# A change to a kernel

A Trainium2 kernel in Tile. Each change is traced through the code before it is run; then its result is given, and at the end why.

## The inputs

From the reference program:

~~~python
D_MODEL = 2048
BATCH = 1
SEQ = 256
DEPTH = 1
DEC_BATCH = 8
DEC_SEQ = 16
PAST_LEN = 128
CHUNK = 64
N_HEADS = 8
HEAD_DIM = 128
ATT_W = N_HEADS * HEAD_DIM
D_CONV = D_MODEL // 2
CONV_W = 31
FFN_CONV_W = 3
D_FF = 5632
Q_BLOCK = 128
EPS = 1e-6
NEG_INF = -1e30
N_IN = 2 * D_CONV + 3 * ATT_W + N_HEADS + 2 * D_MODEL
kernel_name = "hybrid_conformer_fox_streaming_step"
_drawn_inputs = setup_inputs
def setup_inputs(seed: int = 0) -> dict:
    key = jax.random.key(seed)
    ks = jax.random.split(key, 32)
    f32 = jnp.float32
    nrm = lambda k, shape, s: (jax.random.normal(k, shape, f32) * s)
    b_forget = (jnp.linspace(1.0, 6.0, N_HEADS, dtype=f32)[None, :]
                + nrm(ks[7], (DEPTH, N_HEADS), 0.1))
    return {
        "x_prompt": nrm(ks[0], (BATCH, SEQ, D_MODEL), 1.0),
        "x_sample": nrm(ks[1], (DEC_BATCH, DEC_SEQ, D_MODEL), 1.0),
        "cache_k": nrm(ks[2], (DEPTH, DEC_BATCH, PAST_LEN, N_HEADS, HEAD_DIM), 1.0),
        "cache_v": nrm(ks[3], (DEPTH, DEC_BATCH, PAST_LEN, N_HEADS, HEAD_DIM), 1.0),
        "cache_logf": jax.nn.log_sigmoid(b_forget[:, None, None, :]
                                          + nrm(ks[4], (DEPTH, DEC_BATCH, PAST_LEN, N_HEADS), 1.0)),
        "state_conv": nrm(ks[5], (DEPTH, DEC_BATCH, CONV_W - 1, D_CONV), 0.5),
        "state_ffn": nrm(ks[6], (DEPTH, DEC_BATCH, FFN_CONV_W - 1, D_FF), 1.0),
        "norm_mix_g": 1.0 + nrm(ks[8], (DEPTH, D_MODEL), 0.05),
        "w_in": nrm(ks[9], (DEPTH, D_MODEL, N_IN), D_MODEL ** -0.5),
        "b_forget": b_forget,
        "conv_dw_w": nrm(ks[10], (DEPTH, CONV_W, D_CONV), CONV_W ** -0.5),
        "conv_dw_b": nrm(ks[11], (DEPTH, D_CONV), 0.02),
        "conv_ln_g": 1.0 + nrm(ks[12], (DEPTH, D_CONV), 0.05),
        "conv_ln_b": nrm(ks[13], (DEPTH, D_CONV), 0.02),
        "conv_pw_out": nrm(ks[14], (DEPTH, D_CONV, D_MODEL), D_CONV ** -0.5),
        "q_norm_g": 1.0 + nrm(ks[15], (DEPTH, HEAD_DIM), 0.05),
        "k_norm_g": 1.0 + nrm(ks[16], (DEPTH, HEAD_DIM), 0.05),
        "w_att_out": nrm(ks[17], (DEPTH, ATT_W, D_MODEL), ATT_W ** -0.5),
        "w_out": nrm(ks[18], (DEPTH, D_MODEL, D_MODEL), D_MODEL ** -0.5),
        "norm_ffn_g": 1.0 + nrm(ks[19], (DEPTH, D_MODEL), 0.05),
        "w_up": nrm(ks[20], (DEPTH, D_MODEL, 2 * D_FF), D_MODEL ** -0.5),
        "ffn_dw_w": nrm(ks[21], (DEPTH, FFN_CONV_W, D_FF), FFN_CONV_W ** -0.5),
        "ffn_dw_b": nrm(ks[22], (DEPTH, D_FF), 0.02),
        "w_down": nrm(ks[23], (DEPTH, D_FF, D_MODEL), D_FF ** -0.5),
    }
def setup_inputs(seed=0):
    import zlib
    import numpy as np
    out = dict(_drawn_inputs(seed))
    spreads = {}
    factors = {'conv_dw_b': 3.81,
     'conv_ln_g': 2.827,
     'conv_ln_b': 7.848,
     'q_norm_g': 7.641,
     'ffn_dw_b': 5.864}
    for name, (base, spread) in spreads.items():
        noise = np.random.default_rng([zlib.crc32(name.encode()), seed]).standard_normal(out[name].shape)
        drawn = base * np.exp(spread * noise) if base else spread * noise
        out[name] = __import__('jax').numpy.asarray(drawn.astype(out[name].dtype))
    for name, factor in factors.items():
        out[name] = (out[name] * factor).astype(out[name].dtype)
    return out
~~~

## The kernel

This version passes the check below. Parts that the changes do not touch are left out, as marked.

~~~python
from contextlib import ExitStack
import concourse.bass as bass
import concourse.tile as tile
from concourse import mybir
from concourse.masks import make_identity
from concourse._compat import with_exitstack
F32 = mybir.dt.float32
F32R = mybir.dt.float32r
AF = mybir.ActivationFunctionType
ALU = mybir.AluOpType
PSUM = bass.MemoryType.PSUM
ENG = mybir.EngineType
P = 128
DM = 2048
NT = 384
NTT = 3
H = 8
DC = 1024
CW = 31
DFF = 5632
EPS = 1e-6
# ... lines 22 to 29 stand in the diff
TURN_AHEAD, PAIR_AHEAD = 100, 100
LAST_SUMS, SQ_WAIT = 8, 0
EARLY = 4
R_FFN, R_DWB, R_LNG, R_LNB, R_FDB, R_QG, R_N = 0, 16, 24, 32, 40, 84, 85
WARM, FILL = 5, 2
class Planner:
    LAND, INSIDE, SYNC, LEAD, TURNS = 2.2, 5.0, 0.15, 60.0, 10
    def __init__(self, nc, log):
        self.log = log
        fn = nc.python_module().functions[0]
        self.ins = {x.name: x for b in fn.blocks for x in b.instructions}
        self.names = log["names"]
        self.at = {n: i for i, n in enumerate(self.names)}
        self.where, self.ring = {}, {}
        for s in fn.allocations:
            for m in getattr(s, "memorylocations", ()):
# ... lines 46 to 59 left out
        return all(a.memref in self.where for a in (x.ins[0], x.outs[0]))
# ... lines 61 to 95 left out
    def graph(self):
        N = len(self.names)
        succ = [set() for _ in range(N)]
        for n, after in self.log["edges"].items():
# ... lines 100 to 114 left out
        for i, n in enumerate(self.names):
            if n not in self.ins:
                continue
            for a in self.aps(self.ins[n]):
                key = self.ins[n].engine, a.memref
                if str(a.memref).startswith("bank") and key[0] != ENG.PE:
                    if last.get(key, i) != i:
                        fixed.append((last[key], i))
                    last[key] = i
# ... lines 124 to 130 left out
        tiles = sorted(users, key=lambda m: users[m][0])
        live, newest = [], {}
        for m in tiles:
# ... lines 134 to 137 left out
            lo, hi = self.where[m]
            keep = []
            for o in live:
                a, b = self.where[o]
                if a < hi and lo < b:
# ... lines 143 to 146 left out
                    if not (lo <= a and b <= hi):
# ... lines 148 to 152 left out
        setup = max(i for i, n in enumerate(self.names) if n in self.ins and "RegisterMove" in type(self.ins[n]).__name__)
        for i, n in enumerate(self.names):
# ... lines 155 to 169 left out
    def order(self):
# ... lines 171 to 186 left out
        for turn in range(self.TURNS):
# ... lines 188 to 195 left out
            if turn < self.TURNS - 1:
                end = {}
                for i in sorted((i for i in range(N) if eng[i] not in (None, ENG.PE)), key=lambda i: -due[i]):
# ... lines 199 to 205 left out
        ready, held, late = [0.0] * N, 0.0, 0.0
# ... lines 207 to 225 left out
        left = N
        while left:
# ... lines 228 to 236 left out
            i = min(can, key=lambda i: (due[i], i))
# ... lines 238 to 243 left out
            left -= 1
            if dma[i]:
                wire = max(wire, s + cost[i]) + self.size(ins[i])
                done = max(wire, s + cost[i]) + self.land(ins[i])
            for j in list(succ[i]) + list(behind[i]):
                if j in behind[i]:
                    r = s + cost[i]
                else:
                    r = done if dma[i] else s + cost[i] + (self.SYNC if eng[i] and eng[j] and eng[i] != eng[j] else -tail[i])
# ... lines 253 to 272 left out
def hybrid_step(
# ... lines 274 to 277 left out
    norm_mix_g, w_in, b_forget, conv_dw_w, conv_dw_b, conv_ln_g, conv_ln_b,
    conv_pw_out, q_norm_g, k_norm_g, w_att_out, w_out,
# ... lines 280 to 282 left out
):
    nc = tc.nc
    def pool(name, side="left", bufs=1, space=None):
# ... lines 286 to 294 left out
    rp, close_rp = pool("raw", side="right")
# ... lines 296 to 321 left out
    def f(ap):
        return ap.bitcast(F32)
    mm = nc.tensor.matmul
    tr = nc.tensor.transpose
    tt = nc.vector.tensor_tensor
    stt = nc.vector.scalar_tensor_tensor
    ts = nc.vector.tensor_scalar
    p_x0, close_x0 = pool("x0", side="left")
# ... lines 330 to 355 left out
    def newton_rsqrt(r, s, m):
        queued(nc.scalar.activation(s, m, AF.Sqrt), in_first())
        nc.vector.reciprocal(r, s)
        tt(s, r, r, op=ALU.mult)
        tt(s, s, m, op=ALU.mult)
        ts(s, s, -0.5, 1.5, op0=ALU.mult, op1=ALU.add)
        tt(r, r, s, op=ALU.mult)
# ... lines 363 to 367 left out
    def stream_tile():
        made[0] += bool(banks)
        i = made[0] % 4 if banks else 0
        if i < 3:
            return rp.tile([P, 2, 512], F32, tag="raw", bufs=3, name="raw")
        return res["raw"]
    def fetch_row(raw, srcs, k):
        for s in srcs:
            queued(nc.sync.dma_start(raw[:, k, :s.shape[-1]], s[:, k, :]))
    def fetch(srcs):
        raw = stream_tile()
        o = 0
        for s in srcs:
            n = s.shape[-1]
            queued(nc.sync.dma_start(raw[:, :, o:o + n], s), len(plan) >= v_last)
            o += n
        return raw, o
    extra, turns, wide = [], [0], [0]
    pair_raws, pair = {}, {}
    def split_tiles():
        if banks and wide[0]:
            wide[0] += 1
            if wide[0] % 4 == 1:
                return res["wide"]()
        if extra and len(plan) > after_glu + 2:
            turns[0] += 1
            if turns[0] % 4 == 0:
                return [extra[0].tile([P, 2, 512], F32R, tag=tag, bufs=1, name=tag) for tag in ("hi", "lo")]
        if pair.get("wide"):
            turns[0] += 1
            if turns[0] % 4 == 0:
                return pair["wide"]()
        return [wp.tile([P, 2, 512], F32R, tag=tag, bufs=3, name=tag) for tag in ("hi", "lo")]
    def split_rows(hi, lo, raw, o, k):
        first = in_first()
        queued(nc.scalar.copy(hi[:, k, :o], raw[:, k, :o]), first)
        queued(tt(lo[:, k, :o], raw[:, k, :o], f(hi[:, k, :o]), op=ALU.subtract), first)
    def split(raw, o):
        hi, lo = split_tiles()
        split_rows(hi, lo, raw, o, slice(0, 2))
        return hi, lo
    def planned(w, k0, cols, nk, *more):
        for k in range(k0, k0 + nk, 2):
            for cl in (cols,) + more:
                plan.append([w[0, k * P:(k + 2) * P, c:c + n].rearrange("(k p) n -> p k n", p=P) for c, n in cl])
# ... lines 413 to 418 left out
    GA_COLS = [[(O_GA + 512 * g, 512)] for g in range(4)]
    GB_COLS = [[(O_GB + 512 * g, 512)] for g in range(4)]
    N_COLS = [[(512 * g, 512)] for g in range(4)]
# ... lines 422 to 425 left out
    WINO = tuple(range(1, 11))
    UP_STEPS = [(0, ('A', 'B', 'C')), (1, ('A', 'B', 'C')), (2, ('A', 'B', 'C')), (3, ('A', 'B', 'C')), (4, ('A', 'B', 'C')), (5, ('A', 'B', 'C')), (6, ('A', 'B', 'C')), (7, ('A', 'B', 'C', (3, 4), (2, 5), (0, 1), (6, 7)))]
    ABC = ('A', 'B', 'C')
    SEEDED = (1, 2, 3)
    UP_TURNS = ((0, 0, 12), (1, 0, 4), (0, 12, 4), (1, 4, 12))
    AO_STEPS = UP_STEPS[:3] + [(3, ('A', 'B', 'C', (0, 1), (2, 3)))]
    def planned_pair(w, left, right, steps=UP_STEPS):
        def two(k, cols):
            (c, n), = cols
            return w[0, k * P:(k + 2) * P, c:c + n].rearrange("(k p) n -> p k n", p=P)
        for i, kinds in steps:
            for kind in kinds:
                plan.append(("S", kind, i, two(2 * i, left), two(2 * i, right)))
    planned(w_in, 0, V_COLS[0], 16, V_COLS[2])
    planned_pair(w_in, *Q_COLS)
# ... lines 441 to 451 stand in the diff
    planned(w_out, 0, N_COLS[3], 16)
    for what, g, *only in FFN_PLAN:
        if what == "up" and g in WINO:
            gc, uc = (slice(cols[0][0], cols[0][0] + 512) for cols in up_cols(g))
            def two(k, cs):
                return [w_up[0, k * P:(k + 2) * P, cs].rearrange("(k p) n -> p k n", p=P)]
            for i, kinds in UP_STEPS:
                if kinds == "A":
                    plan.append(two(2 * i, gc))
                else:
                    plan.append(("Q", i, kinds, two(2 * i, gc), two(2 * i, uc)))
        elif what == "up":
            for j, k0, nk in UP_TURNS:
                planned(w_up, k0, up_cols(g)[j], nk)
        else:
            for n in only[0] if only else range(4):
                planned(w_down, 4 * g[0], N_COLS[n], 4 * len(g))
# ... lines 469 to 473 left out
    later = []
    x_left = list(range(4, 16, 2))
    def after(units, fn):
        later.append([units, fn])
    def ahead(n):
        while plan and len(ready) < n:
            with tc.high_priority(offset=SPLIT_AHEAD):
                if x_left and (len(plan) - v_last) in range(3, 14, 2):
                    load_x(x_left.pop(0), 2)
                ready.append(operand(plan.pop(0)))
    def pair_raw():
        made[1] += 1
        i = made[1] % 4
        if i < 3:
            return stream_tile()
# ... lines 489 to 495 stand in the diff
                queued(nc.sync.dma_start(raw[:], src), len(plan) >= v_last)
        return pair_raws[key]
    def operand(e):
        if isinstance(e, list):
            return split(*fetch(e))
        _, kind, i, left, right = e
        if kind not in ABC:
            a, b = kind
            return split(pair["t"](a, b + 1, b - a), 512)
        rg, ru = load_pair(e)
        if kind == "B":
            nxt = [x for x in plan[:4] if isinstance(x, tuple) and x[1] == "A"]
            if nxt:
                load_pair(nxt[0])
            t = pair["t"](i, i + 1)[:, 0]
            for out, a, b in ((rg[:, 0], ru[:, 0], rg[:, 0]), (ru[:, 0], ru[:, 0], ru[:, 1]),
                              (t, ru[:, 1], rg[:, 0]), (rg[:, 1], rg[:, 1], t)):
                queued(tt(out, a, b, op=ALU.subtract), in_first())
        return split(ru if kind == "B" else rg, 512)
    def grouped(tiles):
        def get(k):
            t = tiles[k // 4]
            return t[:, 0, k % 4, :], t[:, 1, k % 4, :]
        return get
# ... lines 520 to 527 left out
    def gemm(jobs, sides=(), wide=False):
        for js in jobs:
            js = js if isinstance(js, tuple) else (js,)
            for j in js:
                nb = 4 if j["kind"] == "A" else NTT
                j["banks"] = [(held_tile if i == 2 and (wide or j is not js[0]) else acc_tile)() for i in range(nb)]
                j["ps"] = [b[1] for b in j["banks"]]
            for j, k in [(j, k + i) for k in range(0, js[0]["nk"], 2) for j in js for i in range(2)]:
                nb, n, nk, ps = len(j["ps"]), j["n"], j["nk"], j["ps"]
                kk = k % 2
                if kk == 0:
                    ahead(2 if len(plan) > v_last + 3 else 3)
                    hi, lo = ready.pop(0)
                ah, al = j["act"](k)
                st, sp = k == 0, k == nk - 1
                for m in range(nb):
                    s = slice(m * P, (m + 1) * P)
                    if j["kind"] == "A":
                        o = ps[m][:, :NT]
                        mm(o, hi[:, kk, s], ah, start=st, stop=False)
                        mm(o, hi[:, kk, s], al, start=False, stop=False)
                        mm(o, lo[:, kk, s], ah, start=False, stop=sp)
                    else:
                        o = ps[m][:, :n]
                        mm(o, ah[:, s], hi[:, kk, :n], start=st, stop=False)
                        mm(o, ah[:, s], lo[:, kk, :n], start=False, stop=False)
                        mm(o, al[:, s], hi[:, kk, :n], start=False, stop=sp)
                if sp:
                    with tc.high_priority(offset=EVAC_AHEAD):
                        for m in range(nb):
                            j["evac"](m, ps[m])
                            give(j["banks"][m])
                    if "post" in j:
                        j["post"]()
                    if "done" in j:
                        j["done"]()
                tick(sides)
    def seven(tok, summed, evac, order=UP_STEPS):
        kinds = [(k, i) for i, ks in order for k in ks]
        steps = []
        for k, i in kinds:
            if k == "A":
                steps.append([(0, tok(2 * i, 2), "g"), (1, tok(2 * i + 1, 2), "g"), (1, tok(2 * i + 1, 0), 2), (0, tok(2 * i, 0), 1)])
            elif k == "B":
                steps.append([(0, summed(2, i), 7), (0, tok(2 * i, 2), "u"), (1, summed(3, i), 3), (1, summed(4, i), "u")])
            elif k == "C":
                steps.append([(0, summed(0, i), 5), (1, tok(2 * i + 1, 1), 4)])
            else:
                steps.append([(kk, summed(1, i), 1) for kk, i in enumerate(k)])
        cut = max(j for j, (k, i) in enumerate(kinds) if k == "A") + 1
        uses = {}
        for j, step in enumerate(steps):
            for n, (kk, act, b) in enumerate(step):
                uses.setdefault(b, []).append((j, n))
        head = max(u for u in uses[1] if u[0] < cut)
        ps = {b: (held_tile if b in ("g", 2, 7) else acc_tile)() for b in ("g", 2, 7, "u", 3, 5, 4, 1)}
        for j, step in enumerate(steps):
            ahead(4)
            h, l = ready.pop(0)
            for n, (kk, (ah, al), b) in enumerate(step):
                o, more = ps[b][1][:], b == 1 and j >= cut
                start, stop = (j, n) == uses[b][0], (j, n) in (uses[b][-1], head)
                mm(o, ah, h[:, kk, :], start=start, stop=False, skip_group_check=more)
                mm(o, ah, l[:, kk, :], start=False, stop=False, skip_group_check=more)
                mm(o, al, h[:, kk, :], start=False, stop=stop, skip_group_check=more)
            with tc.high_priority(offset=PAIR_AHEAD):
                if j == head[0]:
                    evac("head", ps[1][1])
                for b in ("g", 2, 7, "u", 3, 4, 5, 1):
                    if uses[b][-1][0] == j:
                        evac(b, ps[b][1])
                        give(ps[b])
            for _ in range(len(step) // 2):
                tick(())
    def pair_rows(dst, scale=None):
        def rows(t, side):
            return dst[:, t, 512 * side:512 * side + 512]
        def put(ps, t, side):
            if scale is None:
                nc.scalar.copy(rows(t, side), ps[:])
            else:
                queued(nc.scalar.activation(rows(t, side), ps[:], AF.Identity, scale=scale[:, t:t + 1]), in_first())
        def add(ps, t, side, base):
            if scale is None:
                tt(rows(t, side), ps[:], rows(t, base), op=ALU.add)
            else:
                queued(stt(rows(t, side), ps[:], scale[:, t:t + 1], rows(t, base), op0=ALU.mult, op1=ALU.add), in_first())
        def ev(b, ps):
            if b in ("head", "g", 7, "u", 3):
                put(ps, *{"head": (0, 0), "g": (2, 0), 7: (1, 1), "u": (2, 1), 3: (0, 1)}[b])
            elif b == 2:
                add(ps, 0, 0, 0)
            elif b == 4:
                add(ps, 1, 0, 1)
            else:
                if b == 1:
                    add(ps, 1, 0, 0)
                add(ps, 0, 1, 1)
                add(ps, 1, 1, 1)
        return ev
# ... lines 628 to 632 left out
    def quarters(x, n=0):
        return flat(x)[:, 1536 * n:1536 * n + 1536].rearrange("p (a m t j) -> p a m t j", a=4, m=4, t=NTT)
# ... lines 635 to 645 left out
    def flat(x):
        x = x[:]
        return x.rearrange("p t n -> p (t n)") if len(x.shape) == 3 else x.rearrange("p a m n -> p (a m n)")
# ... lines 649 to 653 left out
    def job(kind, nk, act, evac, n=512, done=None):
        d = dict(kind=kind, nk=nk, act=act, evac=evac, n=n)
        if done is not None:
            d["done"] = done
        return d
    hT = [gp.tile([P, 2, 4, NT], F32R, tag=f"G{g}", name=f"hT{g}") for g in range(4)]
# ... lines 660 to 663 left out
    def x_chunk(c):
# ... lines 665 to 668 left out
        hi, lo = hT[c // 4][:, 0, c % 4, :], hT[c // 4][:, 1, c % 4, :]
        with tc.high_priority(offset=EVAC_AHEAD):
            queued(nc.scalar.activation(hi, ps[:, :NT], AF.Identity, scale=g))
            queued(stt(lo, ps[:, :NT], g, f(hi), op0=ALU.mult, op1=ALU.subtract))
# ... lines 673 to 676 left out
    def x_sums():
        while late_x:
# ... lines 679 to 681 left out
            nc.scalar.activation(xf[:, c % 4], ps[:, :NT], AF.Identity, scale=gm[:, c:c + 1])
            if c == 15:
                after(LAST_SUMS, lambda: token_sums(xf, qt[:].rearrange("p t n -> p (t n)")[:, 0:1280].rearrange(
                    "p (s k i) -> p s k i", s=5, k=2), sums[3], kept))
            elif c % 4 == 3:
                tm = kt[:].rearrange("p t n -> p (t n)")[:, 1280 * h:1280 * h + 1280]
                token_sums(xf, tm.rearrange("p (s k i) -> p s k i", s=5, k=2), sums[n])
    def token_sums(xf, tm, out, first=lambda d: None):
        x = xf.rearrange("p (k c) (t i) -> p k c t i", c=2, t=NTT)
        first(tt(tm[:, 0], x[:, :, 0, 1], x[:, :, 1, 1], op=ALU.add))
        tt(tm[:, 1], tm[:, 0], x[:, :, 0, 0], op=ALU.subtract)
        first(tt(tm[:, 2], x[:, :, 0, 1], x[:, :, 0, 0], op=ALU.subtract))
        tt(tm[:, 3], x[:, :, 1, 0], tm[:, 1], op=ALU.subtract)
        first(tt(tm[:, 4], x[:, :, 0, 2], x[:, :, 1, 2], op=ALU.add))
        nc.scalar.copy(out[:, 0], tm)
        tt(out[:, 1], tm, f(out[:, 0]), op=ALU.subtract)
# ... lines 698 to 700 left out
    with tc.manual_schedule(engines={ENG.SP, ENG.Activation, ENG.DVE}):
# ... lines 702 to 719 left out
        hi, lo = split_tiles()
        split_rows(hi, lo, first, V_COLS[0][0][1], slice(0, 1))
        x_chunk(0)
        warm_up(FILL)
        split_rows(hi, lo, first, V_COLS[0][0][1], slice(1, 2))
        x_chunk(1)
        ready.append((hi, lo))
# ... lines 727 to 729 left out
    def diagonals(dg, r):
        for t in range(NTT):
            ts(dg[:, t, :], ident[:], r[:, t:t + 1], None, op0=ALU.mult)
        return dg
    def over_partitions(dg, dst):
# ... lines 735 to 737 left out
        nc.scalar.copy(dst, ps[:, :NT])
    p_t, close_t = pool("attT", side="right")
    attT = p_t.tile([P, H, NT], F32, tag="T", name="attT")
# ... lines 741 to 784 left out
    def small_columns():
# ... lines 786 to 788 left out
        ts(qgs[:], col[:, R_QG:R_QG + 1], float(P) ** -0.5, None, op0=ALU.mult)
    def first_norm():
# ... lines 791 to 814 left out
        def pair_t(a, b, step=1):
# ... lines 816 to 819 left out
        pair["raw"] = lambda: p_pr.tile([P, 2, 512], F32, tag="raw3", bufs=1, name="raw")
        pair["wide"] = lambda: [p_pr.tile([P, 2, 512], F32R, tag=tag, bufs=1, name=tag) for tag in ("hi", "lo")]
        mt = p_qkv.tile([P, NTT], F32, name="mt")
        with tc.high_priority(offset=EVAC_AHEAD):
# ... lines 824 to 852 left out
    ha = grouped(hT)
# ... lines 854 to 861 left out
    stt(e[:].rearrange("p a b -> p (a b)"), z[:].rearrange("p a b -> p (a b)"), -1.0,
        z[:].rearrange("p a b -> p (a b)"), op0=ALU.mult, op1=ALU.max)
# ... lines 864 to 866 left out
    tt(e[:], e[:], r[:], op=ALU.mult)
    tt(s2[:], e[:], e[:], op=ALU.mult)
    ts(pl[:], s2[:], 1.0 / 17.0, None, op0=ALU.mult)
    fl = lambda t: t[:].rearrange("p a b -> p (a b)")
    for n in (15, 13, 11, 9, 7, 5, 3):
        stt(fl(pl), fl(pl), 1.0 / n, fl(s2), op0=ALU.add, op1=ALU.mult)
    stt(fl(pl), fl(pl), 1.0, fl(e), op0=ALU.add, op1=ALU.mult)
    ts(z[:], z[:], 0.0, None, op0=ALU.min)
    stt(fl(lg), fl(pl), -2.0, fl(z), op0=ALU.mult, op1=ALU.add)
# ... lines 876 to 891 left out
    def bias_rows():
        for _ in range(14):
            yield
        for i in range(2):
# ... lines 896 to 898 left out
            with tc.high_priority(offset=EVAC_AHEAD):
                nc.vector.tensor_copy(cw[:, i * 124:(i + 1) * 124], ps[:, :124])
                nc.vector.tensor_copy(fw[:, i * 66:(i + 1) * 66], ps[:, 128:128 + 66])
            yield
# ... lines 903 to 906 left out
        with tc.high_priority(offset=EVAC_AHEAD):
            nc.scalar.activation(crow[:, :2 * P], ps[:H, :2 * P], AF.Copy, scale=-1.0)
        yield
        ps = misc_tile()
        mm(ps[:H, :P], lg[:, 2, :], bm[:], start=True, stop=True)
        with tc.high_priority(offset=EVAC_AHEAD):
            nc.scalar.activation(crow[:, 2 * P:], ps[:H, :P], AF.Copy, scale=-1.0)
        yield
# ... lines 915 to 917 left out
        with tc.high_priority(offset=EVAC_AHEAD):
            nc.scalar.copy(drow[:], ps[:64, :P])
        nc.sync.dma_start(c_dr[:], crow[:])
        nc.sync.dma_start(d_dr[:], drow[:])
    def head_rsqrt(a):
        ssf = ssq[:, a].rearrange("p t h -> p (t h)")
        ts(ssf, ssf, 1.0 / P, EPS, op0=ALU.mult, op1=ALU.add)
        return rsqrt(ssf, [P, NTT * H], p_qkv, f"rq{a}")[:].rearrange("p (t h) -> p t h", t=NTT)
    def tokens_of_x(c, t):
        return tuple(x[:, t * P:(t + 1) * P] for x in ha(c))
    def summed_x(n, kp):
        return tuple(sums[kp // 2][:, i, n, kp % 2, :] for i in range(2))
# ... lines 930 to 934 left out
    def scaled(dst, n, r):
        for t in range(NTT):
            x = dst[:, t, 512 * n:512 * (n + 1)].rearrange("p (h d) -> p h d", h=4)
            tt(x, x, r[:, t, 4 * n:4 * n + 4].unsqueeze(2).to_broadcast([P, 4, P]), op=ALU.mult)
    seven(tokens_of_x, summed_x, pair_rows(qt, rs1))
    pair["wide"] = False
# ... lines 941 to 947 left out
    kT = flat(qt).rearrange("p (h x) -> p h x", h=H)
# ... lines 949 to 952 left out
    gemm([tok_job(kt, 512 * i, 512, 0) for i in range(2)], [late_columns(), bias_rows()], wide=True)
    close_b()
    rk = head_rsqrt(0)
    for n in range(2):
        scaled(kt, n, rk)
        for t in range(NTT):
            x = kt[:, t, 512 * n:512 * (n + 1)].rearrange("p (h d) -> p h d", h=4)
            tt(x, x, kg[:].unsqueeze(1).to_broadcast([P, 4, P]), op=ALU.mult)
# ... lines 961 to 964 left out
    gemm([v_jobs[1]])
# ... lines 966 to 968 left out
    pair["close"]()
    p_cs, close_cs = pool("convs")
    ut = p_cs.tile([P, 8, NT], F32, tag="ut", bufs=1, name="ut")
# ... lines 972 to 1012 left out
    def head_scores(d):
# ... lines 1014 to 1035 left out
        for i, (sp_, o, n) in enumerate(segs):
# ... lines 1037 to 1039 left out
            ts(mx[:, 3 + i:4 + i], mx[:, i:i + 1], -1.0, None, op0=ALU.mult)
# ... lines 1041 to 1044 left out
    def head_probs(d):
# ... lines 1046 to 1048 left out
        for i, o in enumerate((0, 1, 2, 4)):
            tr(ps[:, i * P:(i + 1) * P], pr[:, o * P:(o + 1) * P], ident[:])
        nc.scalar.copy(pT[:].rearrange("p a b -> p (a b)"), ps[:])
# ... lines 1052 to 1068 left out
        on = p_att.tile([P, P], F32, tag="on", bufs=2, name="on")
# ... lines 1070 to 1076 left out
    def attention():
        at = {}
        for d in heads:
            for off, step in ((1, head_operands), (4, head_scores), (8, head_probs), (12, head_last)):
                at[ATT_FIRST + 6 * d["h"] + off] = step, d
        at[ATT_FIRST + 6 * H + 4] = head_scores, dict(h=H)
        for t in range(max(at) + 1):
            if t in at:
                step, d = at[t]
                with tc.high_priority(offset=ATT_AHEAD):
                    step(d)
                if step is head_scores and d["h"] + 2 < H:
                    load_k(d["h"] + 2)
                if step is head_probs and d["h"] + 2 < H:
                    load_b(d["h"] + 2)
                if step is head_probs and 0 < d["h"] < H - 1:
                    load_v(d["h"] + 1)
            yield
    def glu_evac(g):
        cs = slice(256 * g, 256 * g + 256)
        spare = flat(kt)[:, g % 2 * 1536:g % 2 * 1536 + 1536]
        tb, ft = (spare[:, 768 * i:768 * i + 768].rearrange("p (a m t j) -> p a m t j", a=4, m=2, t=NTT) for i in range(2))
        def ev(t, ps):
            u = ut[:, 2 * g:2 * g + 2, :].rearrange("p m n -> p (m n)").rearrange("p (t n) -> p t n", t=NTT)
            sg = p_att.tile([P, 256], F32, tag="sgb", bufs=2, name="sgb")
            nc.scalar.activation(sg[:], ps[:, 0:256], AF.Sigmoid, scale=rs1[:, t:t + 1])
            stt(u[:, t, :], ps[:, 256:512], rs1[:, t:t + 1], sg[:], op0=ALU.mult, op1=ALU.mult)
# ... lines 1104 to 1114 left out
            nc.scalar.copy(by_quarter(ut[:, 2 * g:2 * g + 2]), ft.rearrange("p a m t j -> p a (m t) j"))
        return ev
    sm = p_cs.tile([P, NT], F32, name="sm")
    sc = p_cs.tile([P, 8, 32], F32, name="sc")
    nc.gpsimd.memset(sc[:], 0.0)
    p_cs.tile([P, 8], F32, name="align")
    def conv():
# ... lines 1122 to 1129 left out
        def fill(c):
            ext = exts[c] = p_cs.tile([P, 24, 46], F32, tag="ext", bufs=2, name="ext")
            nc.vector.transpose(ext[:, 16:24, 0:32], sc[:])
            u3 = ut[:, c, :].rearrange("p (a t) -> p a t", t=16)
            nc.scalar.copy(ext[:, :, 30:46], u3)
            nc.gpsimd.memset(ext[:, 0, 0:30], 0.0)
            nc.gpsimd.memset(ext[:, 1, 0:14], 0.0)
            nc.scalar.copy(ext[:, 1:16, 14:30], u3[:, 0:15, :])
            nc.scalar.copy(ext[:, 2:16, 0:14], u3[:, 0:14, 2:16])
        def tap(c, w):
            v = exts[c][:, :, w:w + 16]
            o = ut[:, c, :].rearrange("p (a t) -> p a t", t=16)
            wc = cw[:, w * 8 + c:w * 8 + c + 1]
            if w == 0:
                ts(o, v, wc, col[:, R_DWB + c:R_DWB + c + 1], op0=ALU.mult, op1=ALU.add)
            else:
                stt(o, v, wc, o, op0=ALU.mult, op1=ALU.add)
            if w == CW - 1:
                if c == 1:
                    nc.gpsimd.tensor_tensor(sm[:], ut[:, 0, :], ut[:, 1, :], op=ALU.add)
                elif c > 1:
                    nc.gpsimd.tensor_tensor(sm[:], sm[:], ut[:, c, :], op=ALU.add)
        for t in range(-CONV_FIRST, 7 * CONV_LAG + CW):
            for c in range(8):
                w = t - c * CONV_LAG
                if w == -16:
                    load_state(c)
                elif w == -1:
                    fill(c)
                elif 0 <= w < CW:
                    tap(c, w)
            yield
    conv_steps = conv()
    extra.append(p_att)
    load_k(0)
    load_b(0)
    load_v(0)
    load_k(1)
    load_b(1)
    load_v(1)
    att_steps = attention()
    gemm([job("B", 16, ha, glu_evac(g)) for g in range(4)], [att_steps, conv_steps])
    drain(att_steps)
    p_att.tile([P, 24], F32, name="align")
    close_att()
    close_qkv()
    p_hl, close_hl = pool("attHL")
    aHL = [p_hl.tile([P, 2, 4, NT], F32R, tag=f"a{i}", bufs=1, name=f"aHL{i}") for i in range(2)]
    asum = [p_hl.tile([P, 2, 4, NT], F32R, tag="z0", bufs=1, name="asum0")]
    p_z, close_z = pool("z")
    asum.append(p_z.tile([P, 2, 4, NT], F32R, tag="z1", bufs=1, name="asum1"))
    zt = []
    p_sg, close_sg = pool("sig", side="right")
    sgA = p_sg.tile([P, NTT, DM], F32, name="sgA")
    sgB = p_sg.tile([P, NTT, DM], F32, name="sgB")
    for h in range(H):
        hi, lo = aHL[h // 4][:, 0, h % 4, :], aHL[h // 4][:, 1, h % 4, :]
        nc.scalar.copy(hi, attT[:, h, :])
        tt(lo, attT[:, h, :], f(hi), op=ALU.subtract)
    asum = [flat(x)[:, 0:2560].rearrange("p (x s k i) -> p x s k i", x=2, s=5, k=2) for x in asum]
    for n in range(2):
        token_sums(attT[:, 4 * n:4 * n + 4], sgB[:, n, 0:1280].rearrange("p (s k i) -> p s k i", s=5, k=2), asum[n])
    pairT = flat(p_t.tile([P, 2, 4, NT], F32R, tag="T", bufs=1, name="pairT"))
    wide_pair = lambda: [pairT[:, 1024 * i:1024 * i + 1024].rearrange("p (k n) -> p k n", k=2) for i in range(2)]
    pair["raw"] = lambda: sgA[:, 2, 1024:2048].rearrange("p (k n) -> p k n", k=2)
    pair["t"] = lambda a, b, step=1: sgA[:, a // 2, 1024 + 512 * (a % 2):1024 + 512 * (b - a // 2 * 2)].rearrange(
        "p (k n) -> p k n", n=512)
    kept(nc.gpsimd.dma_start(sample_conv[0, :, 0:14, :], state_conv[0, :, 16:30, :]))
    def cols_of(dst, t, n):
        return dst[:, t, n * 512:(n + 1) * 512]
    def sig_evac(dst, n):
        def ev(t, ps):
            nc.scalar.activation(cols_of(dst, t, n), ps[:], AF.Sigmoid, scale=rs1[:, t:t + 1])
        return ev
    def layer_norm():
        la, lb = (p_cs.tile([P, 2, NT], F32, tag="ext", bufs=2, name=f"ln{i}") for i in range(2))
        mu, r = la[:, 0, :], la[:, 1, :]
        vr = p_cs.tile([P, NTT], F32, name="vr")
        ps = misc_tile()
        mm(ps[:, :NT], avg[:], sm[:], start=True, stop=True)
        nc.scalar.copy(mu, ps[:, :NT])
        yield
        yield
        for c in range(8):
            v, sq = ut[:, c, :], lb[:, c % 2, :]
            tt(v, v, mu, op=ALU.subtract)
            if c == 0:
                nc.scalar.activation(sm[:], v, AF.Square)
            else:
                nc.scalar.activation(sq, v, AF.Square)
                tt(sm[:], sm[:], sq, op=ALU.add)
            yield
        yield
        yield
# ... lines 1224 to 1227 left out
        rv = rsqrt(vr[:], [P, NTT], p_cs, "rv")
        yield
        dg = diagonals(lb[:, 0, :].rearrange("p (t k) -> p t k", t=NTT), rv)
        yield
        over_partitions(dg, r)
        yield
        yield
        zt.extend(p.tile([P, 2, 4, NT], F32R, tag=f"z{i}", bufs=1, name=f"zt{i}") for i, p in enumerate((p_hl, p_z)))
        for c in range(8):
            v = ut[:, c, :]
            tt(v, v, r, op=ALU.mult)
            nc.scalar.activation(v, v, AF.Silu, scale=col[:, R_LNG + c:R_LNG + c + 1],
                                 bias=col[:, R_LNB + c:R_LNB + c + 1])
            hi, lo = zt[c // 4][:, 0, c % 4, :], zt[c // 4][:, 1, c % 4, :]
            nc.scalar.copy(hi, v)
            tt(lo, v, f(hi), op=ALU.subtract)
            yield
            yield
    def conv_branch():
        yield from conv_steps
        for _ in range(LN_LAG):
            yield
        yield from layer_norm()
    ln_steps = conv_branch()
    def tokens_of_a(c, t):
        return tuple(x[:, t * P:(t + 1) * P] for x in grouped(aHL)(c))
    def summed_a(n, kp):
        return tuple(asum[kp // 2][:, i, n, kp % 2, :] for i in range(2))
    after(9, lambda: pair.update(wide=wide_pair))
    for n in range(2):
        gemm([job("B", 16, ha, sig_evac(sgA, n))], [ln_steps], wide=True)
        seven(tokens_of_a, summed_a, pair_rows(sgB[:, :, 1024 * n:1024 * n + 1024]), AO_STEPS)
    pair["wide"] = None
    gateT = flat(p_t.tile([P, 8, NT], F32, tag="T", bufs=1, name="gateT"))
    def gated_evac(n):
        def ev(t, ps):
            i = (3 * n + t) % 6
            s = gateT[:, 512 * i:512 * i + 512]
            nc.scalar.activation(s, ps[:], AF.Sigmoid, scale=rs1[:, t:t + 1])
# ... lines 1267 to 1275 stand in the diff
            a = cols_of(sgA, t, n)
            tt(a, ps[:], a, op=ALU.mult)
            tt(a, a, cols_of(sgB, t, n), op=ALU.add)
        return ev
    mixT = p_t.tile([P, 8, NT], F32, tag="T", bufs=1, name="mixT")
    def mix_panel(n):
        ft = quarters(mixT, n % 2)
        turn(sgA[:, :, 512 * n:512 * (n + 1)], quarters(ut, n % 2), ft)
        v = ft.rearrange("p a m t j -> p a (m t) j")
        hi, lo = (by_quarter(mix[n][:, i]) for i in range(2))
        nc.scalar.copy(hi, v)
        tt(lo, v, f(hi), op=ALU.subtract)
    msum = []
    def mix_sums(n, p, tag):
        z = p.tile([P, 2, 4, NT], F32R, tag=tag, bufs=1, name=f"msum{n}")
        out = z[:].rearrange("p x m t -> p x (m t)").rearrange("p x (s k i) -> p x s k i", s=6, k=2)
        msum.append(out)
        x = quarters(mixT, n % 2).rearrange("p a (k c) t j -> p k c t a j", c=2)
        tm = sgB[:, :, 512 * n:512 * n + 512].rearrange("p t (s k a j) -> p t s k a j", s=2, k=2, a=4)
        tm = [tm[:, s // 2, s % 2] for s in range(5)]
        for s, a, b, op in ((0, x[:, :, 0, 1], x[:, :, 1, 1], ALU.add), (1, tm[0], x[:, :, 0, 0], ALU.subtract),
                            (2, x[:, :, 0, 1], x[:, :, 0, 0], ALU.subtract), (3, x[:, :, 1, 0], tm[1], ALU.subtract),
                            (4, x[:, :, 0, 2], x[:, :, 1, 2], ALU.add)):
            tt(tm[s], a, b, op=op)
        v = sgB[:, :, 512 * n:512 * n + 512]
        hi, lo = (z[:, i].rearrange("p m t -> p (m t)").rearrange("p (t n) -> p t n", t=NTT) for i in range(2))
        nc.scalar.copy(hi, v)
        tt(lo, v, f(hi), op=ALU.subtract)
    def panel_done(n):
        def done():
            mix_panel(n)
# ... lines 1307 to 1313 stand in the diff
        close_cv()
        close_t()
        close_z()
        p_r, res["close_r"] = pool("resid", side="right")
        res["y"] = y = p_r.tile([P, NTT, DM], F32, name="y")
        res["rs2"] = p_r.tile([P, NTT], F32, name="rs2")
        res["ss2"] = p_r.tile([P, NTT, 4], F32, name="ss2")
        p_f, res["close_f"] = pool("ffn", side="right")
        res["f"] = p_f
        res["raw"] = p_f.tile([P, 2, 512], F32, name="raw3")
        slots, t2s = {0: ("gr", 0), 1: ("gr", 1), 2: ("uT", 0), 5: ("uT", 1), 3: ("ur", 0), 4: ("ur", 1),
                      6: ("sg", 0), 7: ("sg", 1)}, {}
        def pair_t(a, b, step=1):
            tag, o = slots[a]
            if tag not in t2s:
                t2s[tag] = p_f.tile([P, NTT, 512], F32, tag=tag, bufs=1, name="t2")
            return t2s[tag][:, o:o + len(range(a, b, step))]
        def halves():
            hi = p_f.tile([P, NTT, 512], F32R, tag="tb", bufs=1, name="hi")
            lo = p_f.tile([P, 4, 24, 18], F32R, tag="ext", bufs=1, name="lo")
            return hi[:, 0:2], lo[:].rearrange("p m a s -> p (m a s)")[:, 0:1024].rearrange("p (k n) -> p k n", k=2)
        pair.update(t=pair_t, raw=lambda: res["raw"], wide=halves)
# ... lines 1336 to 1341 left out
    def open_xg():
        close_hl()
        close_cs()
        pair["wide"] = None
# ... lines 1346 to 1348 left out
        res["wide"] = lambda: [p_xg.tile([P, 2, 512], F32R, tag=tag, bufs=1, name=tag) for tag in ("x21h", "x21l")]
        res["late"] = []
        res["sums"] = [p_xg.tile([P, 2, 5, 2, P], F32R, name=f"sums{n}") for n in range(2)]
        res["ext"] = res["f"].tile([P, 4, 24, 18], F32, tag="ext", bufs=1, name="extf")
    after(MIX_SUMS[0], lambda: mix_sums(2, p_hl, "z0"))
    after(MIX_SUMS[1], lambda: mix_sums(3, p_cs, "ut"))
    after(OPEN_RESID, open_resid)
    def wo_add(ps, t, n):
        ys = cols_of(res["y"], t, n)
        tt(ys, ps[:], ys, op=ALU.add)
    def wo_square(ps, t, n):
        nc.scalar.activation(ps[:], cols_of(res["y"], t, n), AF.Square, accum_out=res["ss2"][:, t, n:n + 1])
# ... lines 1361 to 1375 left out
    def tokens_of_mix(c, t):
        return tuple(x[:, t * P:(t + 1) * P] for x in grouped(mix)(c))
    def summed_mix(n, kp):
        return tuple(msum[kp // 2][:, i, n, kp % 2, :] for i in range(2))
    def norm_panel(n):
# ... lines 1381 to 1384 left out
        yT = res["ext"][:].rearrange("p m a s -> p (m a s)")[:, 0:4 * NT].rearrange("p (m n) -> p m n", m=4)
        if n % 2:
            yT = res["f"].tile([P, 4, NT], F32, tag=("sg", "uT")[n // 2], bufs=1, name="yT")[:]
# ... lines 1388 to 1395 left out
        for hi, lo, v in parts:
            nc.scalar.copy(hi, v)
        for hi, lo, v in parts:
            tt(lo, v, f(hi), op=ALU.subtract)
        tm = row_tile("gr" if n == 3 else "ur")
        tm = tm[:].rearrange("p t n -> p (t n)")[:, 0:10 * P].rearrange("p (s k i) -> p s k i", s=5, k=2)
        tt(tm[:, 0], x[:, :, 0, 1], x[:, :, 1, 1], op=ALU.add)
        tt(tm[:, 1], tm[:, 0], x[:, :, 0, 0], op=ALU.subtract)
        tt(tm[:, 2], x[:, :, 0, 1], x[:, :, 0, 0], op=ALU.subtract)
        tt(tm[:, 3], x[:, :, 1, 0], tm[:, 1], op=ALU.subtract)
        tt(tm[:, 4], x[:, :, 0, 2], x[:, :, 1, 2], op=ALU.add)
        if n < 2:
            sums = res["sums"][n]
            nc.scalar.copy(sums[:, 0], tm)
            tt(sums[:, 1], tm, f(sums[:, 0]), op=ALU.subtract)
        else:
            res["late"].append(tm)
    def row_tile(tag):
        return res["f"].tile([P, NTT, 512], F32, tag=tag, bufs=1, name=tag)
    def old_states():
        sfr = res["f"].tile([P, 4, NT], F32, tag="tb", bufs=1, name="sfr")
# ... lines 1417 to 1421 left out
    def wo_done(n):
        def done():
# ... lines 1424 to 1426 left out
        return done
    def second_norm():
# ... lines 1429 to 1431 left out
        ts(m2[:], m2[:], 1.0 / DM, EPS, op0=ALU.mult, op1=ALU.add)
        r2 = rsqrt(m2[:], [P, NTT], p_f, "r2")
        nc.vector.tensor_copy(rs2[:], r2[:])
    gemm([job("B", 16, grouped(mix), wo_evac(0))], wide=True)
    seven(tokens_of_mix, summed_mix, wo_pair(1))
# ... lines 1437 to 1440 left out
    gemm([job("B", 16, grouped(mix), wo_evac(3), done=wo_done(3))], wide=True)
# ... lines 1442 to 1455 left out
    V, A, G, S = (InOrder(e) for e in (nc.vector, nc.scalar, nc.gpsimd, nc.sync))
# ... lines 1457 to 1460 left out
    extf = res["ext"]
# ... lines 1462 to 1471 left out
    def chain(ready, items):
# ... lines 1473 to 1475 left out
        if isinstance(first, list):
            for branch in first:
                chain(ready, branch)
# ... lines 1479 to 1484 left out
    def work(eng, until):
        while True:
            for n, (ready, cost, lag, fn, rest) in enumerate(todo[eng]):
# ... lines 1488 to 1515 left out
    def load_ahead(t):
        while plan and not hold:
            e = plan[0]
            if isinstance(e, list):
                if len(room) < 1 or len(staged) > 2 and room[0] > t + AHEAD:
                    return
                raw = raw_tile()
                load(raw, e)
                staged.append((None, raw))
            elif e[0] == "Q":
# ... lines 1526 to 1530 left out
                for k in e[2]:
                    staged.append(("D",) + k if k[0] not in ABC else {"A": ("A", rg), "B": ("B", ru, rg, e[1]),
# ... lines 1533 to 1544 left out
    def combine(e):
# ... lines 1546 to 1548 left out
        V.tensor_tensor(rg[:, 0, :], ru[:, 0, :], rg[:, 0, :], op=ALU.subtract)
        V.tensor_tensor(ru[:, 0, :], ru[:, 0, :], ru[:, 1, :], op=ALU.subtract)
        V.tensor_tensor(t, ru[:, 1, :], rg[:, 0, :], op=ALU.subtract)
        V.tensor_tensor(rg[:, 1, :], rg[:, 1, :], t, op=ALU.subtract)
        now["DVE"] += 4 * SUM
        formed[0] = e
    def pieces(e):
# ... lines 1556 to 1560 left out
        return [(slice(k, k + 1), t2s[("tb", "ur", "sg")[i // 3]][:, 512 * (i % 3):512 * (i % 3) + 512]
                 .rearrange("p (k n) -> p k n", k=1)) for k, i in enumerate(e[1:])]
    fins, formed = [], [None]
    slack, hold = [0.8], []
    def step(mults, products):
# ... lines 1566 to 1577 left out
        if nxt:
            if nxt[0] == "B" and nxt is not formed[0]:
                combine(nxt)
            hi, lo = split_tiles()
            with tc.high_priority(offset=high):
                for k, x in pieces(nxt):
                    A.copy(hi[:, k], x)
            now["ACT"] += HI
            hi_done = now["ACT"]
        for eng, cost, fn in fins:
            with tc.high_priority(offset=high):
# ... lines 1589 to 1592 left out
        if nxt:
# ... lines 1594 to 1598 left out
            with tc.high_priority(offset=high):
                for k, x in pieces(nxt):
                    V.tensor_tensor(lo[:, k], x, f(hi[:, k]), op=ALU.subtract)
            ready.append((hi, lo))
            if nxt[0] not in ("A", "D"):
                room.append(now["DVE"])
        if staged and staged[0][0] == "B" and staged[0] is not formed[0]:
            with tc.high_priority(offset=high):
                combine(staged[0])
        settle(end + slack[0], end + slack[0])
        with tc.high_priority(offset=high):
# ... lines 1610 to 1645 left out
    def joined(n, items):
        left = [n]
# ... lines 1648 to 1653 left out
    def finish_up(g, tiles, rows=[]):
        gt, ut = Turn(tiles, "gr"), Turn(tiles, "ur")
# ... lines 1656 to 1726 left out
    def wino(g):
# ... lines 1728 to 1750 left out
        ps, tiles = {}, Tiles(g)
# ... lines 1752 to 1765 left out
        for j, halves in enumerate(steps):
# ... lines 1767 to 1778 left out
            done = [b for b in ("g", 2, 7, "u", 3, 4, 5, 1) if uses[b][-1][0] == j]
# ... lines 1780 to 1839 left out
        tiles, bs = Tiles(g), [[], []]
# ... lines 1841 to 1983 left out
~~~

## The check

Each version is built for the chip and then run in the instruction-level simulator with its race detector on. The run must end, and the outputs must be finite and agree with the reference within bounds. A version can fail by a data race, a semaphore race, a deadlock, NaN or inf, wrong values, a read of memory that it has not written, or a refusal by the build. The simulator fills memory that was never written with NaN and refuses most reads of bytes that still belong to an earlier tile. Tile gives a tile its slot at its first write; tiles of one tag take their slots in the order in which the code first writes them, while other ready work may be reordered; a deadlock over slots is found when the kernel is built.

## Change 1, to the kernel above

~~~diff
--- before.py
+++ after.py
@@ -22,8 +22,8 @@
 NEG = -1e30
 O_A, O_B, O_Q, O_K, O_V, O_GA, O_GB = 0, 1024, 2048, 3072, 4096, 5128, 7176
 ATT_FIRST = 5
-CONV_FIRST, CONV_LAG = 24, 17
-LN_LAG = 0
+CONV_FIRST, CONV_LAG = 24, 13
+LN_LAG = 6
 SQ_LAG = 1
 MIX_SUMS, OPEN_RESID, X_AGAIN = (2, 5), 7, (0, 18, 28, 52)
 SPLIT_AHEAD, ATT_AHEAD, EVAC_AHEAD = 150, 250, 400
@@ -441,11 +441,14 @@
     for cols in K_COLS + V_COLS[1:2] + GLU_COLS:
         planned(w_in, 0, cols, 16)
     after_glu = len(plan)
-    for n, cols in enumerate(GA_COLS + GB_COLS):
+    for n, cols in enumerate(GA_COLS[:2]):
         planned(w_in, 0, cols, 16)
-        if n < 2:
-            planned_pair(w_att_out, *N_COLS[2 * n:2 * n + 2], AO_STEPS)
-    for cols in N_COLS:
+        planned_pair(w_att_out, *N_COLS[2 * n:2 * n + 2], AO_STEPS)
+    for cols in GB_COLS + GA_COLS[2:3]:
+        planned(w_in, 0, cols, 16)
+    planned_pair(conv_pw_out, *N_COLS[:2], AO_STEPS)
+    planned(w_in, 0, GA_COLS[3], 16)
+    for cols in N_COLS[2:]:
         planned(conv_pw_out, 0, cols, 8)
     planned(w_out, 0, N_COLS[0], 16)
     planned_pair(w_out, *N_COLS[1:3])
@@ -489,7 +492,7 @@
         return pair["raw"]()
     def load_pair(e):
         _, kind, i, left, right = e
-        key = left.offset, i
+        key = left.tensor.name, left.offset, i
         if key not in pair_raws:
             pair_raws[key] = pair_raw(), pair_raw()
             for raw, src in zip(pair_raws[key], (left, right)):
@@ -1267,9 +1270,35 @@
             b = cols_of(sgB, t, n)
             tt(b, b, s, op=ALU.mult)
         return ev
-    gemm([job("B", 16, ha, sig_evac(sgA, n)) for n in range(2, 4)]
-         + [job("B", 16, ha, gated_evac(n)) for n in range(4)], [ln_steps], wide=True)
+    gemm([job("B", 16, ha, gated_evac(n)) for n in range(4)], [ln_steps], wide=True)
+    pt2 = flat(p_t.tile([P, 8, NT], F32, tag="T", bufs=1, name="pt2"))
+    pair["raw"] = lambda: pt2[:, 2048:3072].rearrange("p (k n) -> p k n", k=2)
+    pair["t"] = lambda a, b, step=1: pt2[:, 0:2048].rearrange("p (k n) -> p k n", k=4)[:, a:b:step]
+    gemm([job("B", 16, ha, sig_evac(sgA, 2))], [ln_steps], wide=True)
     drain(ln_steps)
+    zsum = []
+    for n in range(2):
+        z = flat(p_hl.tile([P, 2, 4, NT], F32R, tag=f"a{n}", bufs=1, name=f"zsum{n}"))
+        z = z[:, 0:2560].rearrange("p (x s k i) -> p x s k i", x=2, s=5, k=2)
+        token_sums(ut[:, 4 * n:4 * n + 4], f(z[:, 1]), z)
+        zsum.append(z)
+    def halves_of(name):
+        t = p_cs.tile([P, 24, 46], F32R, tag="ext", bufs=2, name=name)
+        return t[:].rearrange("p a s -> p (a s)")[:, 0:1024].rearrange("p (k n) -> p k n", k=2)
+    pair["wide"] = lambda: [halves_of(name) for name in ("hi", "lo")]
+    def tokens_of_z(c, t):
+        return tuple(x[:, t * P:(t + 1) * P] for x in grouped(zt)(c))
+    def summed_z(n, kp):
+        return tuple(zsum[kp // 2][:, i, n, kp % 2, :] for i in range(2))
+    branch = flat(ut).rearrange("p (t n) -> p t n", t=NTT)
+    seven(tokens_of_z, summed_z, pair_rows(branch), AO_STEPS)
+    pair["wide"] = None
+    for n in range(2):
+        for t in range(NTT):
+            a = cols_of(sgA, t, n)
+            tt(a, cols_of(branch, t, n), a, op=ALU.mult)
+            tt(a, a, cols_of(sgB, t, n), op=ALU.add)
+    gemm([job("B", 16, ha, sig_evac(sgA, 3))], wide=True)
     mix = [gp.tile([P, 2, 4, NT], F32R, tag=f"G{g}", name=f"mix{g}") for g in range(4)]
     def pw_evac(n):
         def ev(t, ps):
@@ -1307,7 +1336,9 @@
             if n < 2:
                 mix_sums(n, p_hl, f"a{n}")
         return done
-    gemm([job("B", 8, grouped(zt), pw_evac(n), done=panel_done(n)) for n in range(4)], wide=True)
+    for n in range(2):
+        panel_done(n)()
+    gemm([job("B", 8, grouped(zt), pw_evac(n), done=panel_done(n)) for n in range(2, 4)], wide=True)
     res = {}
     def open_resid():
         close_sg()
~~~

### Trace

1. The hunks, in order.
- Constants: `CONV_LAG` 17 to 13, `LN_LAG` 0 to 6. They touch tag "ext" (bufs=2) and the tick at which `layer_norm` runs.
- Weight plan: new order GA0, pair, GA1, pair, GB0..3, GA2, a pair over `conv_pw_out`, GA3, then `conv_pw_out` columns 2 and 3.
- `load_pair`: the key gains `left.tensor.name`.
- Gate section: new tile `pt2` (tag "T"), `zsum` (tags "a0", "a1", F32R), `halves_of` (tag "ext", F32R), `branch` over `ut`, one more `seven`, six pairs of `tt` on `sgA`.
- Last hunk: `panel_done(0)` and `panel_done(1)` are called directly, and the `pw_evac` gemm runs n = 2, 3 only.

2. Plan against consumption. A 16-chunk job takes 8 entries. `AO_STEPS` gives 3·3 + 5 = 14 entries. Consumers in order: sig 0 (8), seven (14), sig 1 (8), seven (14), gated 0..3 (32), sig 2 (8), seven on `zt` (14), sig 3 (8), pw 2 and 3 (4 each). The plan lists the same sequence. The key without the tensor name would collide with `w_att_out` at offset 0, i = 0, and the new name separates them.

3. Can `fill(c)` wait for ever on an "ext" slot? `fill(c)` is issued at t = 13c − 1. It needs the slot of c − 2, whose last tap is at 13(c − 2) + 30 = 13c + 4.
- c = 2: fill at 25, last tap of c = 0 at 30. c = 7: fill at 90, last tap of c = 5 at 95.
- With lag 17 the fill came at 17c − 1, after the last tap at 17c − 4. The fill now precedes the release by 5 steps in program order.
- The taps of c − 2 depend on `exts[c-2]`, `ut[:, c-2]`, `cw` and, at w = 0, `col`, so the dataflow has no cycle, and ready work may be reordered past the waiting first write.
- `load_state(c+1)` at 13c − 3 comes before `fill(c)` at 13c − 1. With lag 17 it came at 17c + 1, after the fill. If `load_state` writes `sc` directly, `nc.vector.transpose(ext[:, 16:24, 0:32], sc[:])` in `fill(c)` reads the state of c + 1, which gives finite wrong values. The body of `load_state` is left out, so this stays open.

4. Is `pt2` available when the pair loads reach it? `ahead(2)` keeps one operand beyond the current one. During the last gated job the lookahead takes only the first GA2 entry, a plain list. The first "A" entry is taken at the last k-pair of the sig 2 gemm, after `pair["raw"]` and `pair["t"]` are rebound. `pt2` holds 8·384 = 3072 floats: `t` uses 0:2048 as four rows of 512, raw uses 2048:3072. Kinds (0,1) and (2,3) give `a:b+1:1`, two rows each, written by `t = pair["t"](i, i + 1)[:, 0]` for i = 0..3 beforehand. The slot follows `gateT`, whose last read lies in the gated gemm.

5. Lookahead at the end of the new `seven`. `ahead(4)` pulls up to three GA3 entries while `pair["wide"]` is still set. Every fourth one gets two "ext" tiles of 24·46 = 1104 elements, of which 1024 are used. The previous holders `la` and `lb` are finished by `drain(ln_steps)`. Both slots of the tag are taken by one hi/lo pair and freed by its matmuls before the next wide turn needs them.

6. `zsum` slots. Tags "a0" and "a1" belonged to `aHL`, last read in the second attention `seven`. `mix_sums(n, p_hl, f"a{n}")` follows after the new `seven` has read `zsum`. The order of first writes is aHL, zsum, msum, each after the readers of the one before.

7. What `token_sums` does with `tm = f(z[:, 1])`. `z` is a `F32R` tile, and `f` is `ap.bitcast(F32)`.
- The five lines `tt(tm[:, s], ...)` write the lo half of `z` through a float32 view.
- `nc.scalar.copy(out[:, 0], tm)` writes hi as float32r.
- `tt(out[:, 1], tm, f(out[:, 0]), op=ALU.subtract)` overwrites the lo half in place, element for element, as float32r.
- The values are right, since each element is read before it is written at the same address, and all 1280 elements are written before the first read.

8. Are those operands legal? `summed_z` hands `zsum[...][:, 1, n, kp % 2, :]` to `mm(o, al, h[:, kk, :], ...)` as a float32r operand. The same bytes of the same tile now have five writers per tile whose output dtype is float32, so they are not rounded to float32r. The Trainium skill page "DMA: Bandwidth & Descriptors" says a float32r destination always casts, so float32r is a converted format and not a relabelling of float32. In the printed code every other `f(...)` stands on an input: `f(hi)`, `f(out[:, 0])`, `f(sums[:, 0])`. Scratch for the sums is always taken from a float32 tile (`kt`, `qt`, `sgB`, `row_tile`), and raw and split tiles are kept apart even where that costs space, as with `sgA[:, 2, 1024:2048]` for raw and `pairT` for hi/lo. This is the only printed write into a float32r matmul operand through a float32 view. The Trainium skill does not say whether the verifier checks every writer or only the last one. If it checks every writer, these ten instructions are refused at build.

9. The source of the sums. `ut[:, 4n:4n+4]` holds the Silu output, written in place in `layer_norm`, the same values that `zt` splits. Shape [P, 4, 384] matches the `attT` call. Channel 2·kp + c maps to `zsum[kp // 2]`, index `kp % 2`, as in `summed_a`.

10. `branch` overwrites `ut`. It is 3 rows of 1024. `token_sums` reads `ut` before the `seven` in program order, and the `seven` reads `zt` and `zsum` only. `pair_rows` writes (0,0), (2,0), (1,1), (2,1), (0,1) by `put` and (1,0) by `add`, and none is read as a base before it is written, in the order used for `sgB`. The `tt` pairs read `sgA` columns 0:1024 at t = 0..2. The old alias `sgA[:, 2, 1024:2048]` is overwritten later by sig 2 and sig 3. `mix_panel(0)` reuses `ut` as scratch after those reads.

11. `mixT` and `mix`. `mixT` takes tag "T" after `pt2` is last read in the `seven`. `mix[g]` takes "G{g}" after `hT`, last read in the sig 3 gemm, which precedes `panel_done(0)`. Both waits point backwards in program order.

12. Weighing. Steps 2, 4, 5, 6, 9, 10 and 11 close. Step 3 leaves a slot wait that reordering should resolve, and a possible wrong read of `sc` that depends on lines left out and would show only in the final values. Step 8 is independent of the schedule and is met at build, before any run: float32 writes into a float32r tile that feeds matmuls. The forecast is a refusal by the build, with a pass as the main alternative if only the last writer counts, and wrong values or a slot deadlock from the shorter lag behind that.

Verdict before the run: the build refuses it (chance of passing: 36 in 100).

### Result

The version deadlocked.

~~~text
DeadlockException: Deadlock detected!
Tile ext_3448 (needed by I-3451, InstMemset from kernel.py::1138) is waiting for a slot of tag 'ext' (without tag= or offset=, a tile's tag is its name) of pool 'convs' (bufs=2); all of that tag's slots are held by ext_2684, ext_3061.
If the tiles on a line above must be live at the same time, raise bufs= for their tag or give some of them another tag.
  line 2012, in kernel: nc = build(dict(chain=[]), order)
  line 2005, in build: with _tile.TileContext(nc) as tc:
~~~

## Trying a fix

The message says `ext_3448`, needed by the memset I-3451 at line 1138 (the first `nc.gpsimd.memset` on `ext` in `fill`), waits while `ext_2684` and `ext_3061` hold both slots. With `CONV_LAG = 13`, `fill(c)` stands at t = 13c - 1 but `tap(c - 2, 30)` at 13c + 4. For c = 2 that is 25 against 30. `fill` also puts `nc.vector.transpose` ahead of those five last taps on DVE. Likely that queue keeps code order, so the transpose waits for a slot that only taps behind it can free; step 3 saw the distance but trusted reordering. A repair by the lag alone puts the last tap first in code order: 2L - 1 > 30, so L is at least 16. Three buffers would also free the slot in time, but cost SBUF whose free space is not printed.

~~~diff
--- before.py
+++ after.py
@@ -23,5 +23,5 @@
 O_A, O_B, O_Q, O_K, O_V, O_GA, O_GB = 0, 1024, 2048, 3072, 4096, 5128, 7176
 ATT_FIRST = 5
-CONV_FIRST, CONV_LAG = 24, 13
+CONV_FIRST, CONV_LAG = 24, 16
 LN_LAG = 6
 SQ_LAG = 1
~~~

With lag 16, `fill(c)` stands at 16c - 1 and the last reader of its slot at 16c - 2, for every c from 2 to 7. `load_state(c + 1)` at 16c again follows `fill(c)`, which closes the other doubt of step 3. The convolution takes 167 steps instead of 146; `drain(ln_steps)` still ends it before `zsum`. The float32 writes of step 8 into `zsum` may now be refused, and the left-out planner may meet another slot conflict. Chance of passing: 57 in 100.

The patched version was refused by the build.

~~~text
DOES NOT COMPILE: [INTERNAL_ERROR] [NCC_INLA001] Unhandled exception with message: === BIR verification failed ===
Reason: Instruction output is consumed by FP32r matmult I-6055 but is not rounded to FP32r
Instruction: I-6000
Opcode: TensorTensor
Instruction Source: (TensorTensor: I-6000)Source Kernel "build:"File "kernel.py",line 694
Output index: 0
Argument AP:
Access Pattern: [[3072,128],[1,256]]
Offset: 1280
Memory Location: {zsum0_5999}@SB<0,100096>(128x12288)#Internal DebugInfo: <zsum0_5999||[128, 2, 4, 384]>
[cut]
~~~

### A second try, on top of the first

The deadlock on tag "ext" is gone; the build now reports a second fault, the one step 8 found. I-6000 at line 694 is `tt(tm[:, 0], ...)` of `token_sums`, with `tm = f(z[:, 1])`: offset 1280 and 256 elements are its first slab in `zsum0_5999`. Matmul I-6055 consumes that tile as float32r, and the float32 write is not rounded, although the later subtraction overwrites it. The message is cut after the location. The fault lies in the change's scratch argument and holds for both n. The scratch, 1280 floats each time, has to lie in float32 tiles. For n = 0 a float32 tile under tag "a1" fits, since `zsum1` is written there only afterwards; for n = 1 `ut[:, 0:4]` serves, as its sums are already taken and `branch` overwrites it.

~~~diff
--- before.py
+++ after.py
@@ -1281,5 +1281,6 @@
         z = flat(p_hl.tile([P, 2, 4, NT], F32R, tag=f"a{n}", bufs=1, name=f"zsum{n}"))
         z = z[:, 0:2560].rearrange("p (x s k i) -> p x s k i", x=2, s=5, k=2)
-        token_sums(ut[:, 4 * n:4 * n + 4], f(z[:, 1]), z)
+        spare = flat(ut) if n else flat(p_hl.tile([P, 2, 4, NT], F32, tag="a1", bufs=1, name="zspare"))
+        token_sums(ut[:, 4 * n:4 * n + 4], spare[:, 0:1280].rearrange("p (s k i) -> p s k i", s=5, k=2), z)
         zsum.append(z)
     def halves_of(name):
~~~

The hi and lo halves of both `zsum` tiles now have only float32r writers, so the refusal should go. Tag "a1" holds `aHL1`, `zspare`, `zsum1` and the mix sums in code order, each the same size, so no space is added. In `ut`, n = 1 writes floats 0 to 1279 and reads from 1536 on. Numerical bounds of the extra `seven` and left-out readers are the remaining risks. Chance of passing: 76 in 100.

The patched version passed the check.

The run confirms both repairs together: lag 16 frees the "ext" slot in time, and sums formed in float32 tiles satisfy the verifier. The patched version was not run on a chip. It cures both faults and gives up the lag of 13, plus a wait of `zsum1` behind `zspare`. That the DVE queue keeps code order was a guess at left-out lines and stays unproven; `LN_LAG = 6` was not tested alone.

## Why change 1 failed

Two rules decide the case. The first is in the deadlock message: tiles that live at the same time must fit `bufs`. Lag 17 kept it with 3 steps to spare, and lag 16 keeps it with 1. What holds the remaining taps back is not shown. The failing call is `build(dict(chain=[]), order)`, and the lines that make and apply that order are left out.

The second rule is in the verifier's refusal: as the message puts it, the output of an instruction, here a `TensorTensor`, that a float32r matmul consumes has to be rounded to float32r, here even though a later write replaces the bytes. Before the change, the scratch of the sums lay in float32 tiles wherever its tile is printed (`sgB`, `row_tile`; the declarations of `kt` and `qt` are left out), and the printed `f(...)` stood only on inputs. The second repair answers the verifier's rule and not a wrong value: the subtraction had already replaced the unrounded bytes before any matmul read them.

On a chip. The build stops while the instructions are being ordered, so no program exists and nothing reaches a chip.

The trace in hindsight. Step 3 had the numbers right ("fill at 25, last tap of c = 0 at 30") and then closed with "the dataflow has no cycle, and ready work may be reordered past the waiting first write". The absence of a cycle in the dataflow may be true; the build refuted the reliance on reordering, since the slot was not released. The printed `bufs=2`, `CW = 31` and lag 13 give each tile a life of 32 steps, so three overlap; that belonged first in the ranking, where step 12 put it last.

Step 8 was right about the second fault. Its argument stretched a DMA cast rule to engine writes, but the first try's run showed that the verifier refuses a float32 write that is overwritten later. The deadlock came first and hid it. In step 7, "all 1280 elements are written before the first read" holds only for the reads by the hi copy and the lo subtraction: the second and fourth `tt` already read slabs 0 and 1 of `tm`. Each of those slabs was written before that read, so the values stay right. Step 3's worry about `sc` rested on left-out lines; the patched version restores the old order of `fill(c)` and `load_state(c + 1)`.

Step 4 counted with `ahead(2)`, but `gemm` calls `ahead(2 if len(plan) > v_last + 3 else 3)`, and the loads of x keyed to `v_last` place that mark near the start of the plan. The gate section therefore likely runs `ahead(3)` and takes the first "A" entry one k-pair earlier, still inside the sig 2 gemm and after the rebinding.

To carry over. When a change shortens the lag of a staggered loop over a tag with fixed `bufs`, count in program order how many tiles of the tag lie between first write and last read. If the count exceeds `bufs`, do not rely on reordering to free a slot; here, with two slots and 31 taps, the last tap comes before the next first write in code order only from a lag of 16 on. Keep float32 scratch out of tiles that feed float32r matmuls, even where a rounded write follows.
